# A change to a kernel

A Trainium2 kernel in raw Bass. Each change is traced through the code before it is run; then its result is given, and at the end why.

## The inputs

From the reference program:

~~~python
D_MODEL = 1024
BATCH = 1
SEQ = 256
DEPTH = 2
GRID_W = 64
CTX_LEN = 256
HEAD_DIM = 64
GROUP_HEADS = 4
GROUP_WIDTH = GROUP_HEADS * HEAD_DIM
N_MIXERS = 4
MIX_WIDTH = N_MIXERS * GROUP_WIDTH
SWA_KV_HEADS = 2
SWA_WINDOW = 128
SWA_BLOCK = 128
MLA_Q_RANK = 256
MLA_KV_RANK = 128
MLA_NOPE = 64
MLA_ROPE = 32
MLA_V = 64
DIFF_QK = 32
DIFF_V = 64
NA_KH = 8
NA_KW = 16
N_GROUPS = 4
EXPERTS_PER_GROUP = 8
N_EXPERTS = N_GROUPS * EXPERTS_PER_GROUP
EXPERT_HIDDEN = 256
TOP_K_IN_GROUP = 2
Q_BLOCK = 128
ROPE_BASE = 10000.0
NORM_EPS = 1e-5
NEG_INF = -1e30
DN_ALPHA = (2 * DEPTH) ** 0.25
DN_BETA = (8 * DEPTH) ** -0.25
SWA_SCALE = HEAD_DIM ** -0.5
MLA_SCALE = (MLA_NOPE + MLA_ROPE) ** -0.5
DIFF_SCALE = DIFF_QK ** -0.5
NA_SCALE = HEAD_DIM ** -0.5
D_IN = sum(IN_SPLITS)
IN_CUTS = tuple(int(v) for v in np.cumsum(IN_SPLITS)[:-1])
kernel_name = 'hymba_style_hybrid_dit_block'
~~~

The reference program's inputs, by name, type and shape:

~~~text
x: float32 [1, 256, 1024]
c: float32 [1, 1024]
ctx: float32 [1, 256, 1024]
c_ctx: float32 [1024]
w_mod: float32 [2, 1024, 6144]
b_mod: float32 [2, 6144]
w_in: float32 [2, 1024, 2464]
attn_sink: float32 [2, 4]
mla_q_norm: float32 [2, 256]
w_uq: float32 [2, 256, 384]
mla_kv_norm: float32 [2, 128]
w_ukv: float32 [2, 128, 512]
lam_q1: float32 [2, 32]
lam_k1: float32 [2, 32]
lam_q2: float32 [2, 32]
lam_k2: float32 [2, 32]
diff_subln: float32 [2, 64]
na_rpb: float32 [2, 4, 15, 31]
w_out: float32 [2, 1024, 1024]
ln1_g: float32 [2, 1024]
ln1_b: float32 [2, 1024]
w_group: float32 [2, 1024, 4]
b_group: float32 [2, 4]
w_router: float32 [2, 1024, 32]
b_router: float32 [2, 32]
w_gate: float32 [2, 4, 8, 1024, 256]
w_up: float32 [2, 4, 8, 1024, 256]
w_down: float32 [2, 4, 8, 256, 1024]
ln2_g: float32 [2, 1024]
ln2_b: float32 [2, 1024]
~~~

## The kernel

This version passes the check below. Parts that the changes do not touch are left out, as marked.

~~~python
import math
from contextlib import ExitStack
import concourse.bass as bass
from concourse import mybir
P = 128
D = 1024
KD = D // P
SEQ = 256
CTX = 256
TOK = SEQ + CTX
DEPTH = 2
D_IN = 2464
GRID_W = 64
NE = 32
FH = 256
ALPHA = (2 * DEPTH) ** 0.25
EPS = 1e-5
NEG = -1e30
F32 = mybir.dt.float32
BF16 = mybir.dt.bfloat16
ALU = mybir.AluOpType
ACT = mybir.ActivationFunctionType
AX = mybir.AxisListType.X
CH = 64
C_ID, C_P16, C_P8, C_BLK = 0, 128, 256, 384
C_COS64, C_SIN64, C_COS32, C_SIN32 = 512, 768, 1024, 1280
C_SWA, C_NA = 1536, 2048
C_IOTA = 2560
C_UP = C_IOTA + 16
C_UPX = C_UP + P
C_UP64 = C_UPX + 65
C_THR = C_UP64 + 32
C_SLOT = C_THR + 8
C_ALL = C_SLOT + CH
V_MOD, V_LN1G, V_LN1B, V_LN2G, V_LN2B, V_QN, V_KVN, V_SUB, V_C, V_CC = 0, 48, 56, 64, 72, 80, 82, 83, 84, 92
R_SINK, R_LAM, R_RB = 0, 4, 132
R_ALL = 168
SH1, SC1, G1, SH2, SC2, G2 = 0, 8, 16, 24, 32, 40
MOD_COLS = 768
MOD_J = MOD_COLS // P
IN_PARTS = [(0, 512), (512, 416), (928, 768), (1696, 768)]
SLOT = 6144
SLOTS = 3
EXTRA = SLOTS
CHUNKS = [NE + 2 * TOK // CH, NE + 2 * SEQ // CH]
T_FIRST, T_ALL, T_N = 0, NE, NE + 1
def load_plan():
    plan = [("mod", 0, c) for c in range(3)] + [("in", 0, c) for c in range(4)]
    plan += [("mod", 0, c) for c in range(3, 8)] + [("mod", 1, c) for c in range(8)]
    experts = [e for e in range(NE) if e != EXTRA]
    plan += [("out", 0, c) for c in range(2)] + [("exp", 0, e) for e in experts]
    plan += [("in", 1, c) for c in range(4)] + [("out", 1, c) for c in range(2)] + [("exp", 1, e) for e in experts]
    return plan
PLAN = load_plan()
INDEX = {w: i for i, w in enumerate(PLAN)}
DMAS = {"mod": 1, "in": 1, "out": 1, "exp": 2}
def arrival(i):
    return i % SLOTS, 16 * sum(DMAS[PLAN[j][0]] for j in range(i % SLOTS, i + 1, SLOTS))
def gate_arrival(i):
    return 16 * sum(PLAN[j][0] == "exp" for j in range(i % SLOTS, i + 1, SLOTS))
def attention_units(l):
    def of(mixer):
        return [[(mixer, h, qt, 0 if qt < 2 else 2) for h in (2 * pair, 2 * pair + 1)]
                for pair in range(2) for qt in range(4 if l == 0 else 2)]
    pairs = [p for both in zip(of("a"), of("c")) for p in both] + of("b") + of("d")
    return [u for p in pairs for u in p]
GROUPS = [
# ... lines 68 to 75 left out
ROPED = ("qa", "ka", "kr", "qd", "kd", "mq")
BY_ACT = ROPED + ("ssq", "sskv", "qn")
LAST_OF_PART = {("va", 0): 0, ("kr", 0): 1, ("vd", 1): 2, ("vn", 1): 3}
PART_OF = {"qa": 0, "ka": 0, "va": 0, "pq": 1, "pkv": 1, "kr": 1, "qd": 2, "kd": 2, "vd": 2, "qn": 3, "kn": 3, "vn": 3}
NACT = [sum(n in BY_ACT for n, _ in GROUPS[:g + 1]) for g in range(len(GROUPS))]
NDVE = [sum(n not in BY_ACT for n, _ in GROUPS[:g + 1]) for g in range(len(GROUPS))]
ROPES = [g for g, (n, _) in enumerate(GROUPS) if n in ROPED]
GI = {g: i for i, g in enumerate(GROUPS)}
SCALE = {"qa": 64 ** -0.5, "ka": 1.0, "kr": 1.0, "qd": 32 ** -0.5, "kd": 1.0, "mq": 96 ** -0.5, "qn": 64 ** -0.5}
PROJ_BANKS = 4
RING = 16
def build(nc, x, ctx_in, w_mod, w_in, w_uq, w_ukv, w_out, w_route, w_gate, w_up, w_down, vecs, rows, bias_na, consts, out):
    with ExitStack() as st:
        def sb(name, shape):
            return st.enter_context(nc.sbuf_tensor(name, shape, F32))
        def sem(name):
            return st.enter_context(nc.semaphore(name))
        def per_layer(name):
            return [sem(f"{name}_{l}") for l in range(DEPTH)]
        TQ = [TOK, SEQ]
# ... lines 96 to 103 left out
        def part(o, *dims):
            n = math.prod(dims)
            v = region[:, o:o + n]
            if len(dims) == 1:
                return v
            return v.rearrange("p (a b) -> p a b", a=dims[0])
        QM = part(0, 4, TOK)
        KM = part(2048, 4, TOK)
        QA = part(4096, 2, TOK)
        KA = part(5120, TOK)
        QDf = part(5632, 2, TOK)
        KDf = part(6656, 2, TOK)
        QN = part(7680, 2, TOK)
        KN = part(8704, 2, TOK)
        V = part(9728, 4, 896)
        VOFF = {"a": 0, "c": 128, "d": 384, "b": 640}
        cst = sb("cst", [P, C_ALL])
# ... lines 121 to 124 left out
        tab = st.enter_context(nc.sbuf_tensor("tab", [P, DEPTH, 65], mybir.dt.int32))
        pos = st.enter_context(nc.sbuf_tensor("pos", [P, DEPTH, 8], mybir.dt.int32))
        gate = sb("gate", [P, DEPTH, 8])
# ... lines 128 to 134 left out
        ones = sb("ones", [P, P])
# ... lines 136 to 148 left out
        rt = part(1536, 4, 104)
        lg = part(1952, 4, 36)
        oh = [part(2096 + 128 * i, 4, NE) for i in range(3)]
        posp = part(2480, 4, NE)
        nch = part(2608, 8)
        nrep = part(2616, P)
# ... lines 155 to 164 left out
        def hpart(i, q):
            return hparts[:, i, q // 2, (q % 2) * 512:(q % 2 + 1) * 512]
        def first_left(l, q):
            return 4 * TQ[0] // P * l + max(1, 2 * q)
        def split_done(l, q):
            return 4 * TQ[0] // P * l + min(2 * q + 3, 4 * TQ[l] // P)
# ... lines 171 to 181 left out
        bank = [st.enter_context(nc.psum_tensor(f"bank{i}", [P, 512], F32)) for i in range(8)]
# ... lines 183 to 232 left out
        s_rexpd = sem("s_rexpd")
# ... lines 234 to 261 left out
        s_dch = sem("s_dch")
# ... lines 263 to 265 left out
        slot_outs = nc.dram_tensor("slot_outs", (CHUNKS[0] * CH, D), F32, kind="Internal").ap()
# ... lines 267 to 275 left out
        def dest(name, i):
            return {"qa": lambda: QA[:, i, :], "ka": lambda: KA[:, :], "qd": lambda: QDf[:, i, :], "kd": lambda: KDf[:, i, :],
                    "qn": lambda: QN[:, i, :], "kn": lambda: KN[:, i, :], "mq": lambda: QM[:, i, :],
                    "kr": lambda: KM[:, 0, :]}[name]()
        def width(l, name):
            return TQ[l] if name in ("qa", "qd", "qn", "mq", "ssq") or name == "pq" else TOK
        def released(i):
            kind, l, c = PLAN[i]
            if kind == "mod":
                return s_mod, 8 * l + c + 1
            if kind == "in":
                return s_grp[l], GI[[g for g, p in LAST_OF_PART.items() if p == c][0]] + 1
            if kind == "out":
                return s_y[l], 4 * (c + 1)
            raise ValueError(kind)
        def mod_bank(i):
            return bank[6 + i % 2] if i < 3 else bank[7]
        @block.sync
        def _(sp):
# ... lines 295 to 318 left out
            while i < len(PLAN):
# ... lines 320 to 329 left out
                    def next_expert(e, back, slot, gate_here):
                        done = sp.value_load(tab[0:1, l, bass.ds(e - (back - 1), 1)], min_val=1, max_val=CHUNKS[l])
                        sp.wait_ge(s_dn[l], done)
                        load("exp", l, e, slot, gate_here)
# ... lines 334 to 347 left out
                if i >= SLOTS:
                    okind, ol, oc = PLAN[i - SLOTS]
                    if okind == "exp":
                        done = sp.value_load(tab[0:1, ol, oc + 1:oc + 2], min_val=1, max_val=CHUNKS[ol])
                        sp.wait_ge(s_dn[ol], done)
                        if oc == NE - 1:
                            for t in range(TQ[ol] // P):
                                sp.wait_ge(s_gat[t], 32 * (ol + 1))
# ... lines 356 to 364 left out
        def _(pool):
            nc.gpsimd.memset(cT[:, :, :], 0.0)
            nc.gpsimd.memset(onesD[:, :], 1.0 / D)
            nc.gpsimd.memset(epst[:, :], EPS)
            nc.gpsimd.memset(ones[:, :], 1.0).then_inc(s_ones, 1)
            pool.wait_ge(s_small, 16 * 4)
            for l in range(DEPTH):
# ... lines 372 to 374 left out
                for h in range(4):
                    nc.gpsimd.tensor_tensor(biasm[:, h, :, :], biasm[:, h, :, :],
                                            cst[:, C_NA:C_NA + 512].rearrange("p (a k) -> p a k", a=2), ALU.add).then_inc(s_biasm[l], 1)
                if TQ[l] > SEQ:
                    for m in range(KD):
                        pool.wait_ge(ln["x"], KD * 2 * l + m + 1)
                        nc.gpsimd.tensor_scalar(hT[:, m, SEQ:TOK], xT[:, m, SEQ:TOK], modT1[:, l, SC2 + m, 1:2],
                                                modT[:, l, SH2 + m, 1:2], ALU.mult, ALU.add).then_inc(s_h2p[l], 1)
                nt = TQ[l] // P
                for q in range(2 * nt + 1):
# ... lines 385 to 393 left out
                pool.sem_inc(s_yfree[l], 1)
                total = pool.value_load(tab[0:1, l, T_ALL:T_ALL + 1], min_val=NE, max_val=CHUNKS[l])
                with pool.Fori(0, total) as g:
                    pool.wait_ge(s_yev[l], g + 1)
# ... lines 398 to 401 left out
                for t in range(nt):
                    for a, y in ((0, y1), (1, y2)):
                        pool.indirect_dma_start(out=y[:, t, :], out_offset=None, in_=slot_outs[:, :],
                                                in_offset=bass.IndirectOffsetOnAxis(ap=pos[:, l, 4 * a + t:4 * a + t + 1], axis=0)).then_inc(s_gat[t], 16)
        @block.scalar
        def _(act):
            chain = [0]
            def link(ins):
                chain[0] += 1
                ins.then_inc(s_ach, 1)
                act.wait_ge(s_ach, chain[0])
            act.dma_start(cst[:, :], consts[:, :]).then_inc(s_small, 16)
            act.dma_start(vrow[:, :, :], vecs.rearrange("l p n -> p l n")).then_inc(s_small, 16)
            act.dma_start(rowv[:, :, :], rows.rearrange("l p n -> p l n")).then_inc(s_small, 16)
            act.dma_start(wr[:, :, :, :].rearrange("p l k n -> p (l k) n"),
                          w_route.rearrange("l (k p) n -> p (l k) n", p=P)).then_inc(s_small, 16)
            def small_weights(l):
                act.dma_start(wuq[:, :, :], w_uq[l].rearrange("(k p) n -> p k n", p=P)).then_inc(s_wqkv[l], 16)
                act.dma_start(wukv[:, :], w_ukv[l]).then_inc(s_wqkv[l], 16)
            def small_bias(l):
                act.dma_start(biasm[:, :, :, :].rearrange("p h a k -> p (h a) k"),
                              bias_na[l].rearrange("h (a p) k -> p (h a) k", p=P)).then_inc(s_bias[l], 16)
# ... lines 424 to 445 left out
            def gated(l, m, src, chunk):
                ins = act.activation(zT[:, m, 0:SEQ], src[:, 0:SEQ], ACT.Copy, scale=modT[:, l, chunk + m, 0:1])
                if TQ[l] > SEQ:
                    ins = act.activation(zT[:, m, SEQ:TOK], src[:, SEQ:TOK], ACT.Copy, scale=modT[:, l, chunk + m, 1:2])
                return ins
            for l in range(DEPTH):
# ... lines 452 to 481 left out
                if l == 0:
                    act.dma_start(slot_outs.rearrange("(p a) (c n) -> p (a c) n", p=P, n=P),
                                  onesD[:, :].unsqueeze(1).to_broadcast([P, CHUNKS[0] * CH // P * KD, P])).then_inc(s_fill, 16)
                act.wait_ge(s_grp[l], len(GROUPS))
                for v in range(len(units[l]) + 2):
# ... lines 487 to 526 left out
                def router_exp(j):
                    act.wait_ge(s_rexp, 2 * l + j + 1)
                    c0, c1 = (0, 4) if j == 0 else (100, 101)
                    act.activation(rt[:, 0:nn, c0:c1], rt[:, 0:nn, c0:c1], ACT.Exp).then_inc(s_rexpd, 1)
                for q in range(2 * nn + 1):
                    if q in (2 * nn - 4, 2 * nn - 2):
# ... lines 533 to 542 left out
                act.wait_ge(s_tab, l + 1)
                total = act.value_load(tab[0:1, l, T_ALL:T_ALL + 1], min_val=NE, max_val=CHUNKS[l])
                with act.Fori(0, total) as g:
                    act.wait_ge(s_hg[l], g + 1)
# ... lines 547 to 558 left out
        def _(dve):
            chain = [0]
            def link(ins):
                chain[0] += 1
                ins.then_inc(s_dch, 1)
                dve.wait_ge(s_dch, chain[0])
# ... lines 565 to 569 left out
            for l in range(DEPTH):
                lam = rowv[:, l, R_LAM:R_LAM + 128].rearrange("p (a b n) -> p a b n", a=2, b=2)
                link(vec.tensor_tensor(lamt[:, :, :], lam[:, :, 0, :], lam[:, :, 1, :], ALU.mult))
                vec.tensor_reduce(lams[:, 2 * l:2 * l + 2], lamt[:, :, :], AX, ALU.add).then_inc(s_lamp, 1)
                dve.wait_ge(s_lamp, l + 1)
                vec.tensor_scalar(nsink[:, l, :], rowv[:, l, R_SINK:R_SINK + 4], -1.0, None, ALU.mult)
            dve.wait_ge(s_lame, 1)
            dve.wait_ge(s_colv, 2)
            for l in range(DEPTH):
                lam_init = 0.8 - 0.6 * math.exp(-0.3 * l)
                link(vec.tensor_tensor(nlam[:, l:l + 1], lams[:, 2 * l + 1:2 * l + 2], lams[:, 2 * l:2 * l + 1], ALU.subtract))
                link(vec.tensor_scalar(nlam[:, l:l + 1], nlam[:, l:l + 1], -lam_init, None, ALU.add))
                link(vec.tensor_scalar(subg[:, l:l + 1], colv[:, l, V_SUB:V_SUB + 1], 1.0 - lam_init, None, ALU.mult))
            for k in range(KD):
                dve.wait_ge(s_tp, k + 1)
                vec.tensor_copy(xT[:, k, :], bank[2 + k % 2][:, :]).then_inc(s_xT, 1)
            def mod_rows(l, c):
                dve.wait_ge(s_mod, 8 * l + c + 1)
                vec.tensor_copy(mrow[:, :], mod_bank(8 * l + c)[0:96, 0:256]).then_inc(s_mrow, 1)
            def mod_columns(l, c):
                dve.wait_ge(s_mtr, 8 * l + c + 1)
                src = mod_bank(8 * l + c)[:, 256:448].rearrange("p (h j n) -> p j h n", h=2, j=3)
                cols = slice(c * MOD_J, (c + 1) * MOD_J)
                bias = colv[:, l, cols].rearrange("p (j h) -> p j h", h=2)
                for a in range(2):
                    vec.tensor_tensor(modT[:, l, cols, a].rearrange("p (j h) -> p j h", h=2), src[:, :, :, a], bias, ALU.add)
                    ins = vec.scalar_tensor_tensor(modT1[:, l, cols, a].rearrange("p (j h) -> p j h", h=2), src[:, :, :, a], 1.0, bias,
                                                   ALU.add, ALU.add)
                ins.then_inc(s_modT, 1)
            for c in range(3):
                mod_rows(0, c)
                mod_columns(0, c)
            def layer_norm_dve(l, w):
                i0 = 2 * l + w
                n = TQ[l]
                for m in range(KD):
                    if w == 0:
                        dve.wait_ge(s_yg[l], m + 1)
                    else:
                        dve.wait_ge(s_yh[l], KD * (n // SEQ - 1) + m + 1)
                    vec.scalar_tensor_tensor(zT[:, m, 0:n], xT[:, m, 0:n], ALPHA, zT[:, m, 0:n], ALU.mult, ALU.add).then_inc(ln["z"], 1)
                dve.wait_ge(ln["mean"], i0 + 1)
                for m in range(KD):
                    dve.wait_ge(ln["z"], KD * i0 + m + 1)
                    vec.tensor_tensor(zT[:, m, 0:n], zT[:, m, 0:n], bank[4][:, 0:n], ALU.subtract).then_inc(ln["cent"], 1)
                dve.wait_ge(ln["std"], i0 + 1)
                link(vec.reciprocal(rstd[:, 0:n], rstd[:, 0:n]))
                for m in range(KD):
                    vec.tensor_tensor(zT[:, m, 0:n], zT[:, m, 0:n], rstd[:, 0:n], ALU.mult).then_inc(ln["zn"], 1)
            for l in range(DEPTH):
                n = TQ[l]
# ... lines 621 to 626 left out
                for m in range(KD):
                    vec.tensor_scalar(hT[:, m, 0:SEQ], xT[:, m, 0:SEQ], modT1[:, l, SC1 + m, 0:1],
                                      modT[:, l, SH1 + m, 0:1], ALU.mult, ALU.add).then_inc(s_h1d[l], 1)
                def rope(r):
                    g = ROPES[r]
# ... lines 632 to 635 left out
                    dve.wait_ge(s_perm[l], r + 1)
                    vec.tensor_tensor(ropet[lo:hi, r % 2, :], bank[4 + r % 2][lo:hi, 0:SEQ], cst[lo:hi, sin:sin + SEQ], ALU.mult)
                    link(vec.tensor_tensor(d, d, cst[lo:hi, cos:cos + SEQ], ALU.mult))
                    vec.tensor_tensor(d, d, ropet[lo:hi, r % 2, :], ALU.add).then_inc(s_rope[l], 1)
                    if name == "kr":
                        dve.wait_ge(s_rope[l], r + 1)
# ... lines 642 to 644 left out
                for g, (name, i) in enumerate(GROUPS):
                    if (name, i) == ("mq", 0):
                        for j in range(2):
                            w = TOK if j else n
                            dve.wait_ge(s_eva[l], NACT[GI[("sskv" if j else "ssq", 0)]])
                            link(vec.reciprocal(prstd[:, j, 0:w], prstd[:, j, 0:w]))
                        for j in range(3):
                            w = TOK if j == 2 else n
                            col = V_KVN if j == 2 else V_QN + j
                            vec.scalar_tensor_tensor(praw[:, j, 0:w], praw[:, j, 0:w], colv[:, l, col:col + 1],
                                                     prstd[:, 1 if j == 2 else 0, 0:w], ALU.mult, ALU.mult).then_inc(s_pn[l], 1)
                    if name not in BY_ACT:
                        dve.wait_ge(s_grp[l], g + 1)
# ... lines 658 to 677 left out
                def normalise_c(j):
                    dve.wait_ge(s_cstd, 3 * l + 3)
                    link(vec.reciprocal(sqr[:, j, 0:n], sqr[:, j, 0:n]))
                    vec.scalar_tensor_tensor(attnT[:, 4 + j, 0:n], attnT[:, 4 + j, 0:n], subg[:, l:l + 1], sqr[:, j, 0:n],
                                             ALU.mult, ALU.mult).then_inc(s_cn, 1)
                uf = first[l]
                vof = [v for v in range(len(units[l])) for _ in range(uf[v + 1] - uf[v])]
                mods = [(0, c) for c in range(3, 8)] + [(1, c) for c in range(8)] if l == 0 else []
                for v in range(len(units[l]) + 4):
                    if v < len(units[l]):
                        mixer, h, qt, k0 = units[l][v]
                        for u in range(uf[v], uf[v + 1]):
                            dve.wait_ge(s_S[l], u + 1)
                            ins = vec.tensor_reduce(nmx[:, u % RING:u % RING + 1], bank[u % 3][:, k0 * P:TOK], AX, ALU.max, negate=True)
                            if mixer == "a":
                                link(ins)
                                ins = vec.tensor_tensor(nmx[:, u % RING:u % RING + 1], nmx[:, u % RING:u % RING + 1], nsink[:, l, h:h + 1], ALU.min)
                            ins.then_inc(s_nm[l], 1)
                    if 1 <= v <= len(units[l]):
                        mixer, h, qt, k0 = units[l][v - 1]
                        for u in range(uf[v - 1], uf[v]):
                            dve.wait_ge(s_exp[l], u + 1)
                            if mixer == "a":
                                link(vec.tensor_tensor(rsum[:, u % RING:u % RING + 1], rsum[:, u % RING:u % RING + 1], esk[:, u % RING:u % RING + 1], ALU.add))
                            link(vec.reciprocal(rinv[:, u % RING:u % RING + 1], rsum[:, u % RING:u % RING + 1]))
                            r = rinv[:, u % RING:u % RING + 1]
                            own = Pr[:, u % 4, k0 * P:TOK]
                            if mixer == "c" and u == uf[v] - 1:
                                link(vec.tensor_scalar(r, r, nlam[:, l:l + 1], None, ALU.mult))
                                one = Pr[:, (u - 1) % 4, k0 * P:TOK]
                                ins = vec.scalar_tensor_tensor(one, own, r, one, ALU.mult, ALU.add)
                            else:
                                ins = vec.tensor_scalar(own, own, r, None, ALU.mult)
                            ins.then_inc(s_norm[l], 1)
                            if mixer == "c" and u < uf[v] - 1:
# ... lines 713 to 718 left out
                        vec.tensor_copy(attnT[:, ch, qt * P:(qt + 1) * P], bank[5 + p % 2][:, 0:P]).then_inc(s_att[l], 1)
                    if mods and v % 4 == 3:
                        mod_rows(*mods[0])
                    if mods and v % 4 == 0 and v:
                        mod_columns(*mods.pop(0))
                    if v == len(units[l]) - 1:
                        normalise_c(0)
                assert not mods
                normalise_c(1)
                layer_norm_dve(l, 0)
                for m in range(KD):
                    dve.wait_ge(ln["x"], KD * 2 * l + m + 1)
                    vec.tensor_scalar(hT[:, m, 0:SEQ], xT[:, m, 0:SEQ], modT1[:, l, SC2 + m, 0:1],
                                      modT[:, l, SH2 + m, 0:1], ALU.mult, ALU.add).then_inc(s_h2d[l], 1)
                dve.wait_ge(s_lg[l], 1)
                for t in range(nt):
                    vec.tensor_tensor(lg[:, t, :], bank[4 + t][:, 0:36], rowv[:, l, R_RB:R_RB + 36], ALU.add).then_inc(s_dch, 1)
                    chain[0] += 1
                dve.wait_ge(s_dch, chain[0])
                def col(i):
                    return rt[:, 0:nt, i:i + 1]
                def bc(i, k):
                    return rt[:, 0:nt, i:i + 1].to_broadcast([P, nt, k])
                def first_max(src, k, m, one):
                    iota = cst[:, C_IOTA:C_IOTA + k]
                    link(vec.tensor_reduce(col(m), src, AX, ALU.max))
                    link(vec.tensor_tensor(rt[:, 0:nt, one:one + k], src, bc(m, k), ALU.is_equal))
                    link(vec.tensor_tensor(rt[:, 0:nt, one:one + k], rt[:, 0:nt, one:one + k],
                                           iota.unsqueeze(1).to_broadcast([P, nt, k]), ALU.mult))
                    link(vec.tensor_reduce(col(99), rt[:, 0:nt, one:one + k], AX, ALU.max))
                    link(vec.tensor_tensor(rt[:, 0:nt, one:one + k], rt[:, 0:nt, one:one + k], bc(99, k), ALU.is_equal))
                first_max(lg[:, 0:nt, 0:4], 4, 96, 8)
                vec.tensor_tensor(rt[:, 0:nt, 0:4], lg[:, 0:nt, 0:4], bc(96, 4), ALU.subtract).then_inc(s_rexp, 1)
                for t in range(nt):
                    prod = rt[:, t, 64:96].rearrange("p (g e) -> p g e", g=4)
                    one = rt[:, t, 8:12].unsqueeze(2).to_broadcast([P, 4, 8])
                    ins = vec.tensor_tensor(prod, lg[:, t, 4:36].rearrange("p (g e) -> p g e", g=4), one, ALU.mult)
                link(ins)
                for t in range(nt):
                    ins = vec.tensor_reduce(rt[:, t, 24:32], rt[:, t, 64:96].rearrange("p (g e) -> p e g", g=4), AX, ALU.add)
                link(ins)
                first_max(rt[:, 0:nt, 24:32], 8, 97, 40)
                link(vec.scalar_tensor_tensor(rt[:, 0:nt, 32:40], rt[:, 0:nt, 40:48], NEG, rt[:, 0:nt, 24:32], ALU.mult, ALU.add))
                first_max(rt[:, 0:nt, 32:40], 8, 98, 48)
                vec.tensor_tensor(col(100), col(98), col(97), ALU.subtract).then_inc(s_rexp, 1)
                dve.wait_ge(s_rexpd, 2 * l + 2)
                link(vec.tensor_reduce(col(101), rt[:, 0:nt, 0:4], AX, ALU.add))
                link(vec.reciprocal(col(101), col(101)))
                link(vec.tensor_scalar(col(102), col(100), 1.0, None, ALU.add))
                link(vec.reciprocal(col(102), col(102)))
                link(vec.tensor_tensor(col(102), col(102), col(101), ALU.mult))
                link(vec.tensor_tensor(col(103), col(102), col(100), ALU.mult))
                for a in range(2):
                    vec.tensor_copy(gate[:, l, 4 * a:4 * a + nt], rt[:, 0:nt, 102 + a])
                for a in range(2):
                    for t in range(nt):
                        ins = vec.tensor_tensor(oh[a][:, t, :].rearrange("p (g e) -> p g e", g=4),
                                                rt[:, t, 8:12].unsqueeze(2).to_broadcast([P, 4, 8]),
                                                rt[:, t, 40 + 8 * a:48 + 8 * a].unsqueeze(1).to_broadcast([P, 4, 8]), ALU.mult)
                link(ins)
                vec.tensor_tensor(oh[2][:, 0:nt, :], oh[0][:, 0:nt, :], oh[1][:, 0:nt, :], ALU.add).then_inc(s_mask, 1)
                dve.wait_ge(s_cnt, l + 1)
                link(vec.tensor_copy(nch[0:NE, 0:1], bank[5][0:NE, 0:1]))
                link(vec.tensor_tensor(rt[0:NE, 0, 56:64], cst[0:NE, C_THR:C_THR + 8], nch[0:NE, 0:1].to_broadcast([NE, 8]), ALU.is_lt))
                link(vec.tensor_reduce(nch[0:NE, 1:2], rt[0:NE, 0, 56:64], AX, ALU.add))
                vec.tensor_scalar(nrep[0:NE, :], ones[0:NE, :], nch[0:NE, 1:2], None, ALU.mult).then_inc(s_nch, 1)
                dve.wait_ge(s_pos, l + 1)
                src = bank[6][:, 0:NE * nt].rearrange("p (t e) -> p t e", t=nt)
                for a in range(2):
                    ins = vec.tensor_tensor(oh[a][:, 0:nt, :], oh[a][:, 0:nt, :], src, ALU.mult)
                link(ins)
                for a in range(2):
                    ins = vec.tensor_reduce(posp[:, 0:nt, a:a + 1], oh[a][:, 0:nt, :], AX, ALU.add)
                link(ins)
                for a in range(2):
                    vec.tensor_copy(pos[:, l, 4 * a:4 * a + nt], posp[:, 0:nt, a])
                vec.tensor_copy(tab[:, l, :], bank[7][:, 0:65]).then_inc(s_tab, 1)
                dve.wait_ge(s_tab, l + 1)
                total = dve.value_load(tab[0:1, l, T_ALL:T_ALL + 1], min_val=NE, max_val=CHUNKS[l])
                def picks(chunk_done):
                    for t in range(nt):
                        ins = vec.tensor_scalar(pick2[:, t, :], cst[:, C_SLOT:C_SLOT + CH], prel[:, 4 + t:5 + t], None, ALU.is_equal)
                    ins.then_inc(s_prel[l], 1)
                    dve.wait_ge(s_prel[l], chunk_done * 2 + 1)
                    for t in range(nt):
                        ins = vec.scalar_tensor_tensor(pick[:, t, :], cst[:, C_SLOT:C_SLOT + CH], prel[:, t:t + 1], pick2[:, t, :],
                                                       ALU.is_equal, ALU.add)
                    ins.then_inc(s_pick[l], 1)
                    dve.wait_ge(s_pick[l], chunk_done + 1)
                    vec.tensor_scalar(prel[:, :], prel[:, :], float(-CH), None, ALU.add).then_inc(s_prel[l], 1)
                    dve.wait_ge(s_prel[l], chunk_done * 2 + 2)
                for a in range(2):
                    ins = vec.tensor_copy(prel[:, 4 * a:4 * a + nt], posp[:, 0:nt, a])
                    if nt < 4:
                        vec.memset(prel[:, 4 * a + nt:4 * a + 4], 0.0)
                link(ins)
                picks(0)
                dve.wait_ge(s_xt[l], 1)
                vec.tensor_copy(xcols[:, :, :].rearrange("p k c -> p (k c)"), bank[0][:, :]).then_inc(s_xc[l], 1)
                picks(1)
                with dve.Fori(0, total) as g:
                    dve.wait_ge(s_sg[l], g + 1)
                    vec.tensor_tensor(hid[:, :], sg[:, :], bank[1][:, P:2 * P], ALU.mult).then_inc(s_hid[l], 1)
                    dve.wait_ge(s_ht[l], g + 1)
                    vec.tensor_copy(hidT[:, :], bank[2][:, 0:P]).then_inc(s_hte[l], 1)
                    dve.wait_ge(s_xt[l], g + 2)
                    vec.tensor_copy(xcols[:, :, :].rearrange("p k c -> p (k c)"), bank[0][:, :]).then_inc(s_xc[l], 1)
                    picks(g + 2)
                for t in range(nt):
                    dve.wait_ge(s_gat[t], 32 * (l + 1))
                    link(vec.tensor_scalar(y1[:, t, :], y1[:, t, :], gate[:, l, t:t + 1], None, ALU.mult))
                    vec.scalar_tensor_tensor(y1[:, t, :], y2[:, t, :], gate[:, l, 4 + t:5 + t], y1[:, t, :], ALU.mult, ALU.add).then_inc(s_cmb[l], 1)
                layer_norm_dve(l, 1)
            for t in range(2):
                for j in range(4):
                    q = 4 * t + j
                    dve.wait_ge(s_ot, q + 1)
                    vec.tensor_copy(xin[:, t, 256 * j:256 * (j + 1)], bank[q % 2][:, 0:256]).then_inc(s_oe, 1)
        @block.tensor
        def _(pe):
            mm = nc.tensor.matmul
            pe.wait_ge(s_small, 64)
            for l in range(DEPTH):
                nc.tensor.transpose(bank[l][:, 0:P], vrow[:, l, :], ident).then_inc(s_vt, 1)
            pe.wait_ge(s_xin, 32)
            for k in range(KD):
                if k >= 2:
                    pe.wait_ge(s_xT, k - 1)
                for t in range(4):
                    ins = nc.tensor.transpose(bank[2 + k % 2][:, t * P:(t + 1) * P], xin[:, t, k * P:(k + 1) * P], ident)
                ins.then_inc(s_tp, 1)
            def arrived(i):
                s, n = arrival(i)
                pe.wait_ge(w_here[s], n)
                return slots[:, s, :]
            def modulation(l, c):
                w = arrived(INDEX["mod", l, c]).rearrange("p (k n) -> p k n", k=KD)
                if 8 * l + c >= 3:
                    pe.wait_ge(s_modT, 8 * l + c)
                elif c == 2:
                    pe.wait_ge(s_modT, 1)
                for k in range(KD):
                    for j in range(3):
                        ins = mm(mod_bank(8 * l + c)[32 * j:32 * (j + 1), 0:256], cT[:, k, :], w[:, k, 256 * j:256 * (j + 1)],
                                 start=(k == 0), stop=(k == KD - 1))
                ins.then_inc(s_mod, 1)
            def modulation_columns(l, c):
                pe.wait_ge(s_mrow, 8 * l + c + 1)
                for h in range(2):
                    ins = nc.tensor.transpose(mod_bank(8 * l + c)[:, 256 + 96 * h:256 + 96 * (h + 1)], mrow[:, h * P:(h + 1) * P],
                                              ident[0:96, 0:96])
                ins.then_inc(s_mtr, 1)
            def keep_warm(count, columns=512):
                for _ in range(count):
                    mm(bank[6][:, 0:columns], onesD[:, :], cst[:, 0:columns], start=True, stop=True)
            def mean_pe(l, w, m):
                pe.wait_ge(ln["z"], KD * (2 * l + w) + m + 1)
                return mm(bank[4][:, 0:TQ[l]], onesD[:, :], zT[:, m, 0:TQ[l]], start=(m == 0), stop=(m == KD - 1))
            def layer_norm_pe(l, w):
                i0 = 2 * l + w
                n = TQ[l]
                mean_pe(l, w, KD - 2)
                mean_pe(l, w, KD - 1).then_inc(ln["mean"], 1)
                for m in range(KD):
                    pe.wait_ge(ln["sq"], KD * i0 + m + 1)
                    mm(bank[5][:, 0:n], ones[:, :], sqr[:, m % 2, 0:n], start=(m == 0), stop=(m == KD - 1)).then_inc(ln["sqs"], 1)
                keep_warm(4 * n // TOK)
                for m in range(KD):
                    pe.wait_ge(ln["zn"], KD * i0 + m + 1)
                    keep_warm(1, n // 2)
            def projection(l, g, w):
                name, i = GROUPS[g]
                o = bank[g % PROJ_BANKS]
                n = width(l, name)
                def features(lhs, out, rhs_n):
                    for k in range(KD):
                        ins = mm(out, lhs(k), hT[:, k, 0:rhs_n], start=(k == 0), stop=(k == KD - 1))
                    return ins
                def tokens(c0, nc_, tiles):
                    for a, t in enumerate(tiles):
                        for k in range(KD):
                            ins = mm(o[:, a * nc_:(a + 1) * nc_], hT[:, k, t * P:(t + 1) * P], w[:, k, c0:c0 + nc_],
                                     start=(k == 0), stop=(k == KD - 1))
                    return ins
# ... lines 903 to 918 left out
                if name == "ssq":
                    mm(o[:, 0:n], ones[:, :], psq[:, 0, 0:n], start=True, stop=False)
                    return mm(o[:, 0:n], ones[:, :], psq[:, 1, 0:n], start=False, stop=True)
                if name == "sskv":
                    return mm(o[:, :], ones[:, :], psq[:, 2, :], start=True, stop=True)
                if name == "mk":
                    return mm(o[0:64, :], wukv[:, i * P:i * P + 64], praw[:, 2, :], start=True, stop=True)
                if name == "mv":
                    for a in range(2):
                        t = 2 * i + a
                        ins = mm(o[:, a * 256:(a + 1) * 256], praw[:, 2, t * P:(t + 1) * P],
                                 wukv[:, :].rearrange("p (h a c) -> p h a c", h=4, a=2)[:, :, 1, :], start=True, stop=True)
                    return ins
                mm(o[0:96, 0:n], wuq[:, 0, 96 * i:96 * (i + 1)], praw[:, 0, 0:n], start=True, stop=False)
                return mm(o[0:96, 0:n], wuq[:, 1, 96 * i:96 * (i + 1)], praw[:, 1, 0:n], start=False, stop=True)
            def permute(l, r):
                g = ROPES[r]
                name, i = GROUPS[g]
                lo, hi = (64, 96) if name in ("kr", "mq") else (0, 128)
                c = C_P16 if name in ("qa", "ka") else C_P8
                pe.wait_ge(s_eva[l], NACT[g])
                if r >= 2:
                    pe.wait_ge(s_rope[l], r - 1)
                mm(bank[4 + r % 2][lo:hi, 0:SEQ], cst[lo:hi, c + lo:c + hi], dest(name, i)[lo:hi, 0:SEQ],
                   start=True, stop=True).then_inc(s_perm[l], 1)
            pe.wait_ge(s_cT, 1)
            pe.wait_ge(s_ones, 1)
# ... lines 946 to 948 left out
            for l in range(DEPTH):
# ... lines 950 to 952 left out
                pe.wait_ge(s_h1d[l], KD)
                part = None
                done = 0
                for g, (name, i) in enumerate(GROUPS):
                    if PART_OF.get(name) is not None and PART_OF[name] != part:
                        part = PART_OF[name]
                        w = arrived(INDEX["in", l, part])[:, 0:KD * IN_PARTS[part][1]].rearrange("p (k n) -> p k n", k=KD)
# ... lines 960 to 981 left out
                for v in range(len(units[l]) + 4):
                    if v < len(units[l]):
                        mixer, h, qt, k0 = units[l][v]
                        q = slice(qt * P, (qt + 1) * P)
                        for u in range(uf[v], uf[v + 1]):
# ... lines 987 to 1001 left out
                            more = mixer in "ad" and k0 == 0
                            ins = mm(bank[u % 3][:, k0 * P:TOK], qs, ks, start=True, stop=not more)
                            if more:
                                if mixer == "a":
                                    extra = cst[:, C_SWA + SEQ * qt:C_SWA + SEQ * (qt + 1)]
                                else:
                                    pe.wait_ge(s_biasm[l], 4)
                                    extra = biasm[:, h, qt, :]
                                ins = mm(bank[u % 3][:, 0:SEQ], ident, extra, start=False, stop=True)
                            ins.then_inc(s_S[l], 1)
                    if 2 <= v < len(units[l]) + 2:
# ... lines 1013 to 1024 left out
                    if v >= 4 and v % 2 == 0:
# ... lines 1026 to 1030 left out
                        for kt in range(k0, 4):
                            for i in range(2):
                                c0 = VOFF[mixer] + 64 * (h // 2 if mixer == "a" else h + i)
                                ins = mm(bank[5 + p % 2][64 * i:64 * (i + 1), 0:P], V[:, kt, c0:c0 + 64],
                                         PTs[:, (2 * p + i) % 3, kt * P:(kt + 1) * P], start=(kt == k0), stop=(kt == 3))
                        ins.then_inc(s_O[l], 1)
                    if mods and v % 4 == 3:
                        modulation(*mods[0])
                    if mods and v % 4 == 0 and v:
                        modulation_columns(*mods.pop(0))
                    step = v - (len(units[l]) - 8)
                    if step in (1, 4):
                        j = step // 4
                        pe.wait_ge(s_csq, 2 * l + j + 1)
                        if j == 0:
                            pe.wait_ge(s_modT, 16)
                        else:
                            pe.wait_ge(s_cstd, 3 * l + 1)
                        mm(bank[7][:, 0:n], cst[:, C_BLK:C_BLK + P], sqr[:, j, 0:n], start=True, stop=True).then_inc(s_css, 1)
                pe.wait_ge(s_att[l], 3 * len(units[l]) // 8)
                for m in range(KD):
                    w = arrived(INDEX["out", l, m // 4])[:, 0:KD * 512].rearrange("p (k n) -> p k n", k=KD)
                    if m >= 4:
                        pe.wait_ge(s_yg[l], m - 3)
                    for k in (0, 1, 2, 3, 4, 6, 7, 5):
                        if m == 0 and k in (4, 5):
                            pe.wait_ge(s_cn, 2 * l + k - 3)
                        if m == 0 and k == 6:
                            pe.wait_ge(s_att[l], len(units[l]) // 2)
                        ins = mm(bank[m % 4][:, 0:n], w[:, k, (m % 4) * P:(m % 4 + 1) * P], attnT[:, k, 0:n],
                                 start=(k == 0), stop=(k == 5))
                    ins.then_inc(s_y[l], 1)
                    if m >= 2:
                        mean_pe(l, 0, m - 2)
                layer_norm_pe(l, 0)
                for k in range(KD):
                    pe.wait_ge(s_h2d[l], k + 1)
                    if n > SEQ:
                        pe.wait_ge(s_h2p[l], k + 1)
                    for t in range(nt):
                        ins = mm(bank[4 + t][:, 0:36], hT[:, k, t * P:(t + 1) * P], wr[:, l, k, :], start=(k == 0), stop=(k == KD - 1))
                ins.then_inc(s_lg[l], 1)
                for q in range(2 * nt):
                    if q >= 4:
                        pe.wait_ge(s_toke[l], q - 3)
                    for a in range(4):
                        ins = nc.tensor.transpose(bank[q % 4][:, a * P:(a + 1) * P], hT[:, 4 * (q % 2) + a, (q // 2) * P:(q // 2 + 1) * P], ident)
                    ins.then_inc(s_tok[l], 1)
                pe.wait_ge(s_mask, l + 1)
                for t in range(nt):
                    ins = mm(bank[5][0:NE, 0:P], oh[2][:, t, :], ones[:, :], start=(t == 0), stop=(t == nt - 1))
                ins.then_inc(s_cnt, 1)
                keep_warm(2)
                pe.wait_ge(s_nch, l + 1)
                for t in range(nt):
                    o = bank[6][:, NE * t:NE * (t + 1)]
                    mm(o, cst[:, C_UP:C_UP + P], oh[2][:, t, :], start=True, stop=False)
                    for b in range(t):
                        mm(o, ones[:, :], oh[2][:, b, :], start=False, stop=False)
                    mm(o, nrep[0:NE, :], cst[0:NE, C_UP64:C_UP64 + NE], start=False, stop=True)
                mm(bank[7][:, 0:65], nrep[0:NE, :], cst[0:NE, C_UPX:C_UPX + 65], start=True, stop=True).then_inc(s_pos, 1)
                def columns(k0, k1):
                    for k in range(k0, k1):
                        for t in range(nt):
                            for i in range(3):
                                ins = mm(bank[0][:, k * CH:(k + 1) * CH], hparts[:, i, t, k * P:(k + 1) * P], pick[:, t, :],
                                         start=(t == 0 and i == 0), stop=(t == nt - 1 and i == 2))
                    return ins
                def expert(e, here, w, wd):
                    first_g = pe.value_load(tab[0:1, l, bass.ds(e + T_FIRST, 1)], min_val=0, max_val=CHUNKS[l])
                    count = pe.value_load(tab[0:1, l, bass.ds(e + T_N, 1)], min_val=1, max_val=1 + 2 * TOK // CH)
                    with pe.Fori(0, count) as j:
                        g = first_g + j
                        for s, value in here:
                            pe.wait_ge(s, value)
                        pe.wait_ge(s_xc[l], g + 1)
                        for k in range(KD):
                            for f in range(2):
                                ins = mm(bank[1][f * CH:(f + 1) * CH, 0:2 * P].rearrange("p (a f) -> p a f", a=2), xcols[:, k, :],
                                         w.rearrange("p (a k f) -> p a k f", a=2, k=KD)[:, :, k, f * P:(f + 1) * P],
                                         start=(k == 0), stop=(k == KD - 1))
                        ins.then_inc(s_hg[l], 1)
                        pe.wait_ge(s_pick[l], g + 2)
                        columns(0, 6)
                        pe.wait_ge(s_hid[l], g + 1)
                        nc.tensor.transpose(bank[2][:, 0:P], hid[:, :], ident).then_inc(s_ht[l], 1)
                        columns(6, KD).then_inc(s_xt[l], 1)
                        pe.wait_ge(s_hte[l], g + 1)
                        for f in range(2):
                            for c in range(2):
                                ins = mm(bank[3][c * CH:(c + 1) * CH, :], hidT[:, f * CH:(f + 1) * CH], wd[:, f * D + c * 512:f * D + (c + 1) * 512],
                                         start=(f == 0), stop=(f == 1))
                        ins.then_inc(s_dn[l], 1)
                pe.wait_ge(s_tab, l + 1)
                keep_warm(1)
                pe.wait_ge(s_pch, split_done(l, 2 * nt - 1))
                pe.wait_ge(s_pick[l], 1)
                columns(0, KD).then_inc(s_xt[l], 1)
                keep_warm(1)
                def in_slot(e, n, r0=None):
                    slot, all_here = arrival(n)
                    here = [(w_here[slot], all_here), (g_here[slot], gate_arrival(n))]
                    if r0 is not None:
                        here = [(w_here[slot], r0 * (16 * DMAS["exp"]) + all_here), (g_here[slot], r0 * 16 + gate_arrival(n))]
                    expert(e, here, slots[:, slot, 0:4096], slots[:, slot, 4096:6144])
# ... lines 1136 to 1138 left out
                e1 = EXTRA + 1
                rounds = (NE - e1) // SLOTS
                with pe.Fori(0, rounds) as r0:
                    for a in range(SLOTS):
                        in_slot(r0 * SLOTS + (e1 + a), INDEX["exp", l, e1 + a], r0)
                for e in range(e1 + SLOTS * rounds, NE):
                    in_slot(e, INDEX["exp", l, e])
                for h in range(n // SEQ):
# ... lines 1147 to 1165 left out
def shape_constants():
# ... lines 1167 to 1171 left out
    c[p, C_P8 + (p ^ 8)] = 1
    c[:, C_BLK:C_BLK + P] = (p[:, None] // 64 == p[None] // 64) / 64.0
    t = np.arange(SEQ)
    for width, o_cos, o_sin in ((64, C_COS64, C_SIN64), (32, C_COS32, C_SIN32)):
        r, half = width // 2, width // 4
        inv = (np.float32(10000.0) ** (-np.arange(half, dtype=np.float32) / np.float32(half))).astype(np.float32)
        d = p % width
        pos = np.where((d < r)[:, None], (t // GRID_W)[None], (t % GRID_W)[None]).astype(np.float32)
        ang = pos * inv[d % half][:, None]
        c[:, o_cos:o_cos + SEQ] = np.cos(ang)
        c[:, o_sin:o_sin + SEQ] = np.sin(ang) * np.where(d % r < half, -1.0, 1.0)[:, None]
    q = np.arange(SEQ).reshape(2, P).T[:, :, None]
    k = t[None, None, :]
    c[:, C_SWA:C_SWA + 512] = np.where(np.abs(k - q) <= 128, 0, NEG).reshape(P, 512)
    start = np.clip(q % GRID_W - 8, 0, GRID_W - 16)
    c[:, C_NA:C_NA + 512] = np.where((k % GRID_W >= start) & (k % GRID_W < start + 16), 0, NEG).reshape(P, 512)
    c[:, C_IOTA:C_IOTA + 16] = 16 - np.arange(16)
    c[:, C_UP:C_UP + P] = p[:, None] < p[None]
    e = np.arange(NE)
    c[0:NE, C_UPX:C_UPX + NE + 1] = e[:, None] < np.arange(NE + 1)[None]
    c[0:NE, C_UPX + T_N:C_UPX + T_N + NE] = np.eye(NE)
    c[0:NE, C_UP64:C_UP64 + NE] = CH * (e[:, None] < e[None])
    c[:, C_THR:C_THR + 8] = [-1] + [CH * a for a in range(1, 8)]
    c[:, C_SLOT:C_SLOT + CH] = np.arange(CH)
    return c
def kernel(**inputs):
# ... lines 1198 to 1201 left out
    def r128(v):
        return v.reshape(DEPTH, -1, P)
# ... lines 1204 to 1207 left out
    rows = np.concatenate([a["attn_sink"], a["lam_q1"], a["lam_k1"], a["lam_q2"], a["lam_k2"], a["b_group"], a["b_router"]], -1)
    rows = np.ascontiguousarray(np.broadcast_to(rows[:, None, :], (DEPTH, P, R_ALL)))
    w = a["w_in"]
    w_in = np.concatenate([w[:, :, 0:64], w[:, :, 128:192], w[:, :, 64:128], w[:, :, 192:]], -1)
    t = np.arange(SEQ)
    row_off = (t[None] // GRID_W) - (t[:, None] // GRID_W) + 7
    col_off = np.clip((t[None] % GRID_W) - (t[:, None] % GRID_W) + 15, 0, 30)
    bias = a["na_rpb"][:, :, row_off, col_off]
    ins = {
# ... lines 1217 to 1220 left out
    }
    nc = bacc.Bacc("TRN2", target_bir_lowering=False, num_devices=1)
    arrays, args = {}, []
    for name, v in ins.items():
        v = np.ascontiguousarray(v)
        arrays[f"in_{name}"] = v
        args.append(nc.dram_tensor(f"in_{name}", v.shape, mybir.dt.from_np(v.dtype), kind="ExternalInput").ap())
    args.append(nc.dram_tensor("out_0", (1, SEQ, D), F32, kind="ExternalOutput").ap())
# ... lines 1229 to 1232 left out
~~~

## The check

Each version is built for the chip and then run in the instruction-level simulator with its race detector on. The run must end, and the outputs must be finite and agree with the reference within bounds. A version can fail by a data race, a semaphore race, a deadlock, NaN or inf, wrong values, a read of memory that it has not written, or a refusal by the build. The simulator fills memory that was never written with NaN and refuses most reads of bytes that still belong to an earlier tile.

## Change 1, to the kernel above

~~~diff
--- before.py
+++ after.py
@@ -761,15 +761,6 @@
                 link(vec.scalar_tensor_tensor(rt[:, 0:nt, 32:40], rt[:, 0:nt, 40:48], NEG, rt[:, 0:nt, 24:32], ALU.mult, ALU.add))
                 first_max(rt[:, 0:nt, 32:40], 8, 98, 48)
                 vec.tensor_tensor(col(100), col(98), col(97), ALU.subtract).then_inc(s_rexp, 1)
-                dve.wait_ge(s_rexpd, 2 * l + 2)
-                link(vec.tensor_reduce(col(101), rt[:, 0:nt, 0:4], AX, ALU.add))
-                link(vec.reciprocal(col(101), col(101)))
-                link(vec.tensor_scalar(col(102), col(100), 1.0, None, ALU.add))
-                link(vec.reciprocal(col(102), col(102)))
-                link(vec.tensor_tensor(col(102), col(102), col(101), ALU.mult))
-                link(vec.tensor_tensor(col(103), col(102), col(100), ALU.mult))
-                for a in range(2):
-                    vec.tensor_copy(gate[:, l, 4 * a:4 * a + nt], rt[:, 0:nt, 102 + a])
                 for a in range(2):
                     for t in range(nt):
                         ins = vec.tensor_tensor(oh[a][:, t, :].rearrange("p (g e) -> p g e", g=4),
@@ -824,6 +815,16 @@
                     dve.wait_ge(s_xt[l], g + 2)
                     vec.tensor_copy(xcols[:, :, :].rearrange("p k c -> p (k c)"), bank[0][:, :]).then_inc(s_xc[l], 1)
                     picks(g + 2)
+                dve.wait_ge(s_rexpd, 2 * l + 2)
+                link(vec.tensor_reduce(col(101), rt[:, 0:nt, 0:4], AX, ALU.add))
+                link(vec.reciprocal(col(101), col(101)))
+                link(vec.tensor_scalar(col(102), col(100), 1.0, None, ALU.add))
+                link(vec.reciprocal(col(102), col(102)))
+                link(vec.tensor_tensor(col(102), col(102), col(101), ALU.mult))
+                link(vec.tensor_tensor(col(103), col(102), col(100), ALU.mult))
+                for a in range(2):
+                    ins = vec.tensor_copy(gate[:, l, 4 * a:4 * a + nt], rt[:, 0:nt, 102 + a])
+                link(ins)
                 for t in range(nt):
                     dve.wait_ge(s_gat[t], 32 * (l + 1))
                     link(vec.tensor_scalar(y1[:, t, :], y1[:, t, :], gate[:, l, t:t + 1], None, ALU.mult))
@@ -1080,14 +1081,13 @@
                 for t in range(nt):
                     ins = mm(bank[5][0:NE, 0:P], oh[2][:, t, :], ones[:, :], start=(t == 0), stop=(t == nt - 1))
                 ins.then_inc(s_cnt, 1)
-                keep_warm(2)
+                keep_warm(1)
                 pe.wait_ge(s_nch, l + 1)
-                for t in range(nt):
-                    o = bank[6][:, NE * t:NE * (t + 1)]
-                    mm(o, cst[:, C_UP:C_UP + P], oh[2][:, t, :], start=True, stop=False)
-                    for b in range(t):
-                        mm(o, ones[:, :], oh[2][:, b, :], start=False, stop=False)
-                    mm(o, nrep[0:NE, :], cst[0:NE, C_UP64:C_UP64 + NE], start=False, stop=True)
+                o = bank[6][:, 0:NE * nt].rearrange("p (t e) -> p t e", t=nt)
+                mm(o, cst[:, C_UP:C_UP + P], oh[2][:, 0:nt, :], start=True, stop=False)
+                for b in range(nt - 1):
+                    mm(o[:, b + 1:nt, :], ones[:, :], oh[2][:, b, :].unsqueeze(1).to_broadcast([P, nt - 1 - b, NE]), start=False, stop=False)
+                mm(o, nrep[0:NE, :], cst[0:NE, C_UP64:C_UP64 + NE].unsqueeze(1).to_broadcast([NE, nt, NE]), start=False, stop=True)
                 mm(bank[7][:, 0:65], nrep[0:NE, :], cst[0:NE, C_UPX:C_UPX + 65], start=True, stop=True).then_inc(s_pos, 1)
                 def columns(k0, k1):
                     for k in range(k0, k1):
~~~

### Trace

1. Hunks, in the diff's order.
 - Hunk 1 removes from DVE's router section the wait on `s_rexpd`, six linked operations on `rt` columns 100 to 103, and the two copies into `gate[:, l, ...]`.
 - Hunk 2 puts the same work after DVE's `Fori(0, total)` and before the combine loop, with `link(ins)` on the last copy.
 - Hunk 3 changes PE: one `keep_warm` matmul fewer on bank 6. The per-tile position groups in bank 6 become one group over `o = bank[6][:, 0:NE * nt]`, with broadcast moving operands. Bank 7 and `s_pos` stay.

2. Does anything between the old and the new place need `gate`? The printed readers are `gate[:, l, t:t + 1]` and `gate[:, l, 4 + t:5 + t]` in the combine loop, both after the new block. `col(101)`, `col(102)` and `col(103)` have no other printed reader. The one-hot step reads `rt[:, t, 8:12]` and `rt[:, t, 40 + 8 * a:48 + 8 * a]`, that is 40:48 and 48:56. All of these come from `first_max`, whose last operation is linked. The one-hots lose no producer.

3. Do the inputs of the moved block survive until then? It reads `rt` columns 0:4 and 100. After the old place DVE writes into `rt` only `rt[0:NE, 0, 56:64]`. ACT writes 0:4 (j = 0) and 100:101 (j = 1, `c0, c1 = (100, 101)`), and these are the wanted exponentials. By address, `rt` is `part(1536, 4, 104)`, columns 1536 to 1951. `lg` is 1952 to 2095, the `oh` tiles 2096 to 2479, `posp` 2480 to 2607, `nch` 2608 to 2615, `nrep` 2616 to 2743. None meets `rt`. The declarations of `y1`, `y2`, `xcols`, `sg`, `hid`, `hidT`, `pick` and `prel` are in left-out lines. Whether one of them shares columns 1536 to 1951 cannot be read here, and the printed offsets suggest a sequential layout. `QM` spans 0 to 2047 and does overlap. Its layer 1 writes come from projections behind `pe.wait_ge(s_h1d[l], KD)`, which DVE increments after the moved block in its own order, and after a layer norm that consumes the combine's result.

4. Does removing the early wait expose ACT's second exponential to DVE? DVE writes `col(100)` and increments `s_rexp` on that instruction. ACT waits for `2 * l + j + 1`, so for 2 in layer 0 and 4 in layer 1, then rewrites column 100 in place. Meanwhile DVE now reads 8:12 and 40:56 and writes 56:64: disjoint bytes. Next, DVE's late access to 100 and 0:4 follows `dve.wait_ge(s_rexpd, 2 * l + 2)`. Both increments of that layer are by ACT, attached to the activations, so the count 2 (then 4) means both are complete. In layer 1 DVE's new `rt` writes follow layer 0's late wait. ACT and DVE stay ordered on every shared byte.

5. Could a wait now be circular? ACT runs `router_exp` from its `q` loop, before `act.wait_ge(s_tab, l + 1)`. It needs `s_rexp`, which DVE raises before anything that moved. DVE reaches `s_mask`, `s_nch` and `s_tab` without `s_rexpd`, a weaker demand than before. By the time DVE leaves its expert loop ACT has supplied `s_sg` inside its own loop, so it has already passed both exponentials. The late wait is met.

6. Does the chain count stay right across the `Fori`? `link` counts in Python while `s_dch` counts at run time, so a link in the loop body would break it. The body's operations increment `s_hid`, `s_hte`, `s_xc`, and `picks` uses `s_prel` and `s_pick`: no link. With the links moved past the loop, each still adds one to both sides.

7. Order inside the moved block. The Trainium skill's VectorE page warns that a per-partition scalar written by the preceding DVE operation is read stale without a semaphore. The tensor_reduce, both reciprocals, the add and the two multiplies are linked. The two `gate` copies run in order and the second carries `link(ins)`, so the count arrives at its completion, behind the first in the strict FIFO. Only then does `tensor_scalar(y1, ..., gate[...])` read. In the old place the copies carried no link and were covered by later ones; here the new link is required, and it is present.

8. The PE hunk, layer 0, nt = 4. `o` is [128, 4, 32], 128 fp32, 512 bytes in one bank. The first matmul has stationary `C_UP` [128, 128] and moving `oh[2][:, 0:4, :]` [128, 4, 32], start=True, so it writes every one of the 128 columns. Then b = 0 adds `ones` times oh of tile 0 to o[:, 1:4], with a [128, 3, 32] broadcast. b = 1 adds to o[:, 2:4], b = 2 to o[:, 3:4] with a broadcast of count 1. Tile t = 3 gets b = 0, 1, 2; t = 1 gets b = 0; t = 0 none. That matches `for b in range(t)`. The last matmul adds `C_UP64`, [32, 4, 32] with K = 32, to all four tiles and stops. Layer 1, nt = 2: b = 0 only, o[:, 1:2], then the base. Same sums, in whole numbers small enough to be exact in fp32.

9. Do the written bits agree? The Trainium skill's PSUM page says that a first matmul clears the bits over the bank and sets them for the columns written, and that later ones add where the bit is set. All later outputs are subsets of the first's 128 columns on all 128 partitions, so each one adds. No other start in bank 6 falls inside the group: the keep_warm matmul precedes it in PE order, and bank 7's start is another zero region. Accumulating onto part of a started range also occurs in the attention scores (`bank[u % 3][:, 0:SEQ]` after `k0 * P:TOK`).

10. Are the operands legal? The moving operands start at partition 0 and take their partitions from dim 0. The later dims are element steps, one of them 0 from `to_broadcast`. The Trainium skill describes later dims as step and count pairs and states no bar for a repeated read in a matmul. A three-dimensional moving operand with a matching three-dimensional output is already used in `expert`. Free sizes are 128, 96, 64, 32, 128, under 512. Shapes match pair by pair.

11. Bank 6 ordering. DVE reads it after `dve.wait_ge(s_pos, l + 1)`, incremented on the last PE matmul, and PE completes in order. PE's next bank 6 write is `keep_warm(1)` after `pe.wait_ge(s_tab, l + 1)`, which DVE raises after its linked multiplies with `src`. `keep_warm(1)` in place of 2 drops a result that nobody reads. `nrep` is still read after `s_nch`.

12. Weighing. No printed line yields a fault. The riskiest new access is the late read of `rt` columns 0:4 and 100 after the expert loop. `dve.wait_ge(s_rexpd, 2 * l + 2)` closes it for ACT, and the printed offsets close it for the neighbours. An alias with `y1` or another buffer in the left-out declarations is the remaining doubt, and would show as a race or wrong values. Second is the step-0 moving operand. The forecast is a pass.

Verdict before the run: it passes the check (chance of passing: 86 in 100).

### Result

The version passed the check.

## Why change 1 passed

A near version failed with a data race:

~~~text
RaceCondition: Single-core race (core 0)
READ(gate) without proper synchronization with prior op WRITE(gate) which is DVE instruction #1025, but this READ is only synchronized with DVE instructions through #1024.
Prior Instruction I-3010 : DVE TensorCopy wait:S[s_dch]>=188 out=[dt.float32@gate_set:[[16, 128], [1, 4]]] in=[dt.float32@region_set+1638:[[13312, 128], [104, 4]]] 
[cut]
~~~

From that version to this one:

~~~diff
--- before.py
+++ after.py
@@ -824,5 +824,6 @@
                 link(vec.tensor_tensor(col(103), col(102), col(100), ALU.mult))
                 for a in range(2):
-                    vec.tensor_copy(gate[:, l, 4 * a:4 * a + nt], rt[:, 0:nt, 102 + a])
+                    ins = vec.tensor_copy(gate[:, l, 4 * a:4 * a + nt], rt[:, 0:nt, 102 + a])
+                link(ins)
                 for t in range(nt):
                     dve.wait_ge(s_gat[t], 32 * (l + 1))
@@ -1081,5 +1082,5 @@
                     ins = mm(bank[5][0:NE, 0:P], oh[2][:, t, :], ones[:, :], start=(t == 0), stop=(t == nt - 1))
                 ins.then_inc(s_cnt, 1)
-                keep_warm(2)
+                keep_warm(1)
                 pe.wait_ge(s_nch, l + 1)
                 o = bank[6][:, 0:NE * nt].rearrange("p (t e) -> p t e", t=nt)
~~~

The moved block could most easily have broken between the `gate` copies and their first reader. At the old place the one-hot multiplies and their `link(ins)` followed the copies, and later links came too, all long before the combine loop. At the new place `tensor_scalar(y1, ..., gate[:, l, t:t + 1])` comes next, after a wait on `s_gat[t]`, which Pool's gathers raise and which says nothing about DVE's copies.

`link(ins)` on the second copy keeps it right: DVE waits for that copy to complete, and the first copy precedes it on the same in-order engine.

The near version left the copies unlinked. Its message names the first copy: the source `region_set+1638` is column 1536 + 102, and the output is `gate`. It is DVE instruction #1025, while the read is synchronized only through #1024. The last link before it is on the `col(103)` multiply. The message's `wait:S[s_dch]>=188` stands on the copy itself.

The rule is in the message, and the VectorE page agrees: program order and the DRAIN do not make a same-engine read-after-write safe. No run here was on a chip. The merged matmuls in bank 6 also passed in the simulator.

The trace in hindsight. Step 7 decided it: it saw that the new place lacks the later links that covered the copies and that `link(ins)` is now required. Recounted: `rt` 1536 to 1951, `nrep` 2616 to 2743, six linked operations, 128 columns in bank 6. The pass settles, for the simulator, step 3's doubt about aliases in left-out declarations and step 10's broadcast moving operands, including the step of 0; a chip run is not run. Step 5's `s_sg` order and step 3's buffer placement rested on left-out lines.

To carry over. When a block of DVE writes moves to just before its reader, check that the last write is itself waited on, since the links that used to follow it stayed behind.
